# A change to a kernel

A Trainium2 kernel in Tile for eight cores. Each change is traced through the code before it is run; then its result is given, and at the end why.

## The inputs

From the reference program:

~~~python
D_MODEL = 1024
BATCH = 1
SEQ = 256
DEPTH = 1
HEAD_DIM = 64
A_HEADS = 8
B_HEADS = 8
N_SELF_HEADS = A_HEADS + B_HEADS
W_A = A_HEADS * HEAD_DIM
W_B = B_HEADS * HEAD_DIM
MOBA_BLOCK = 256
MOBA_TOPK = 3
MOBA_Q_CHUNK = 64
Q_BLOCK = 128
DSA_KV_RANK = 256
IDX_HEADS = 8
IDX_DIM = 32
DSA_TOPK = 256
REL_BUCKETS = 32
REL_MAX_DIST = 128
X_HEADS = 4
W_X = X_HEADS * HEAD_DIM
MEM_LEN = 256
N_GROUPS = 4
EXPERTS_PER_GROUP = 8
N_EXPERTS = N_GROUPS * EXPERTS_PER_GROUP
EXPERT_TOPK = 2
D_EXPERT = 512
MOE_BLOCK = 256
EPS = 1e-6
NEG = -1e30
OFF_AQ = 0
OFF_AK = OFF_AQ + W_A
OFF_AV = OFF_AK + W_A
OFF_BQ = OFF_AV + W_A
OFF_CKV = OFF_BQ + W_B
OFF_IQ = OFF_CKV + DSA_KV_RANK
OFF_IK = OFF_IQ + IDX_HEADS * IDX_DIM
OFF_IW = OFF_IK + IDX_DIM
OFF_GA = OFF_IW + IDX_HEADS
OFF_GB = OFF_GA + D_MODEL
IN_COLS = OFF_GB + D_MODEL
kernel_name = 'hybrid_moba_dsa_hmoe_block'
~~~

The reference program's inputs, by name, type and shape, before any split over the cores:

~~~text
x: bfloat16 [1, 256, 1024]
mem: bfloat16 [1, 256, 1024]
rel_bias: bfloat16 [32, 16]
final_norm: bfloat16 [1024]
norm_mix: bfloat16 [1, 1024]
w_in: bfloat16 [1, 1024, 4648]
ckv_norm: bfloat16 [1, 256]
w_uk: bfloat16 [1, 256, 512]
w_uv: bfloat16 [1, 256, 512]
w_oa: bfloat16 [1, 512, 1024]
w_ob: bfloat16 [1, 512, 1024]
w_out: bfloat16 [1, 1024, 1024]
norm_x: bfloat16 [1, 1024]
mem_norm: bfloat16 [1, 1024]
wq_x: bfloat16 [1, 1024, 256]
wk_x: bfloat16 [1, 1024, 256]
wv_x: bfloat16 [1, 1024, 256]
wo_x: bfloat16 [1, 256, 1024]
norm_moe: bfloat16 [1, 1024]
w_group: bfloat16 [1, 1024, 4]
b_group: bfloat16 [1, 4]
w_router: bfloat16 [1, 1024, 32]
b_router: bfloat16 [1, 32]
w1: bfloat16 [1, 32, 1024, 512]
w3: bfloat16 [1, 32, 1024, 512]
w2: bfloat16 [1, 32, 512, 1024]
~~~

## The kernel

This version passes the check below. Parts that the changes do not touch are left out, as marked.

~~~python
import math
import numpy as np
import ml_dtypes
from concourse import mybir
import concourse.bass as bass
DBG = None
EPS = 1e-6
BF = mybir.dt.bfloat16
F32 = mybir.dt.float32
OP = mybir.AluOpType
ACTF = mybir.ActivationFunctionType
AX = mybir.AxisListType.X
NEG = -1e30
def input_shard_spec():
    e = (None, ("core_a", "core_b", "hbm"), None, None)
    return {"w1": e, "w3": e, "w2": e, "mem": (None, ("core_a", "core_b", "hbm"), None)}
def _t5(dist):
    n = np.maximum(dist, 0)
    nf = np.maximum(n, 1).astype(np.float32)
    large = 16 + (np.log(nf / np.float32(16)) / math.log(8) * 16).astype(np.int32)
    return np.where(n < 16, n, np.minimum(large, 31))
def _consts():
# ... lines 23 to 34 left out
    f["BM2"] = bm2
    f["M32"] = (np.arange(128)[:, None] % 32 == np.arange(128)[None, :] % 32).astype(np.float32)
    f["iota32p"] = np.tile(np.arange(1, 33, dtype=np.float32), (128, 1))
    f["iota32"] = np.tile(np.arange(32, dtype=np.float32), (128, 1))
# ... lines 39 to 48 left out
    for j in range(512):
        if d[j] >= 0:
            oh[int(bk[j]), j] = 1
        else:
            oh[32, j] = NEG
    def pack(dct, dt):
        off, o = {}, 0
        for k, v in dct.items():
            off[k] = (o, v.shape[1])
            o += v.shape[1]
        return np.concatenate(list(dct.values()), 1).astype(dt), off
    return pack(f, np.float32), pack(b, ml_dtypes.bfloat16), oh.astype(ml_dtypes.bfloat16)
def kernel(tc, ins, outs):
    nc = tc.nc
# ... lines 63 to 67 left out
    tt = np.arange(256)
    cm_np = np.where(tt[None, :] <= tt[:, None], 0.0, NEG).astype(np.float32)
    cm_d = nc.inline_tensor(cm_np, name="cm")
    RG = [list(range(8))]
    def dbg(n, ap):
        if DBG is not None:
            DBG(n, ap)
    with tc.sbuf_pool(name="sb", bufs=1) as pool, tc.psum_pool(name="ps", bufs=8) as pp, tc.tile_pool(
        name="dr", bufs=1, space=bass.MemoryType.DRAM
    ) as dp:
        def T(shape, dt, name, tag=None, bufs=1):
            if tag is None:
                return pool.tile(shape, dt, name=name)
            return pool.tile(shape, dt, name=name, tag=tag, bufs=bufs)
        def PS(n, dt=F32):
            p = pp.tile([128, 512], F32, name=n, tag="b", bufs=8)
            return p if dt is F32 else p.bitcast(dt)
        def mm(out, lhsT, rhs, start, stop, tp=None):
            t_.matmul(out, lhsT, rhs, start=start, stop=stop, tile_position=tp, skip_group_check=True)
        r_ck = T([128, 8, 128], BF, "r_ck")
        r_k = T([128, 8, 32], F32, "r_k")
# ... lines 89 to 98 left out
        r_P2 = T([128, 2, 1024], BF, "r_P2")
        s.preload_act_table_set("natural_log_exp_and_others")
        chain = []
        def ld(dst, src, cap=768):
# ... lines 103 to 108 left out
            if i >= 0:
                tc.add_manual_dep(
# ... lines 111 to 116 left out
        def wv(k, *idx):
            w = ins[k][0]
            for a in idx:
                w = w[a]
            return w.rearrange("(c p) f -> p c f", p=128)
        pid = nc.sync.partition_id()
        pidv = nc.vector.partition_id()
# ... lines 124 to 153 left out
        CM = T([32, 256], F32, "CM")
# ... lines 155 to 158 left out
        ld(x[:], ins["x"][0].rearrange("(a q) f -> q a f", q=128), 9999)
        wck = T([128, 8, 256], BF, "wck", "wck", 1)
        ld(wck[:], win[:, :, 2048:2304], 9999)
        for a in range(2):
            nc.sync.dma_start(out=CM[a * 16 : a * 16 + 16, :], in_=cm_d[bass.ds(pid * 16 + a * 128, 16), :])
# ... lines 164 to 169 left out
        def cfx(k):
            o, n = cfo[k]
            return cf[:, o : o + n]
        def cbx(k):
            o, n = cbo[k]
            return cb[:, o : o + n]
        ident, identb = cfx("ident"), cbx("identb")
        ms_cm = tc.manual_schedule()
# ... lines 178 to 183 left out
        with cc_cm as cc, ms_cm:
            sem = list(cc.sems)
            def xchg(i, dst, src, sizes=None, **kw):
                dst = dst[:]
                inc = cc.remote_dma_broadcast_einops(dst, src, remote_sem=sem[i], sizes=sizes, **kw)
                cc.wait_inc(sem[i], inc, acquire=[dst])
            def warm(n):
                pw_ = PS("pwarm")
                for _ in range(n):
                    mm(pw_[:], onesb[:], onesb[:].unsqueeze(1).to_broadcast([128, 4, 128]), True, True)
            def rsq(out, in_, scale=1.0):
                n = out.shape[0]
                s.activation(out, in_, ACTF.Ln, bias=c_eps[0:n, 0:1], scale=scale)
                s.activation(out, out, ACTF.Exp, scale=-0.5)
            def sigm(out, z):
                s.activation(z, z, ACTF.Exp, scale=-1.0)
                s.activation(z, z, ACTF.Ln, bias=c_eps[:, 1:2])
                s.activation(out, z, ACTF.Exp, scale=-1.0)
            def bc(ap, shape, d):
                return ap.unsqueeze(d).to_broadcast(shape)
            pg = PS("pg", BF)
            t_.transpose(pg[:, 0:8], gr0[:], identb[0:8, 0:8])
# ... lines 206 to 224 left out
            gd = dp.tile([128, 2, 384], BF, name="gd")
            pus = []
            for j in range(2):
                pu = PS("pu")
                mm(pu[:, 0:384], relc[:, j, :], OHt[:, 0:384], True, True)
                pus.append(pu)
            prbo = PS("prbo")
            mm(prbo[:, 0:32], rso[:].to_broadcast([32, 128]), ident[0:32, 0:32], True, True)
            rBo = T([128, 32], F32, "rBo")
            s.copy(rBo[:], prbo[:, 0:32])
# ... lines 235 to 247 left out
            def tok(ap):
                return ap.rearrange("p (a r q) -> p a r q", a=2, r=8)
            xs = T([128, 8, 2, 256], BF, "xs", "xs", 1)
            pxs = []
            def x_tr(b2):
                px = PS("px", BF)
                for b in range(2):
                    for a in range(2):
                        t_.transpose(
                            px[:, b * 256 + a * 128 : b * 256 + a * 128 + 128],
                            x[:, a, (b2 * 2 + b) * 128 : (b2 * 2 + b) * 128 + 128],
                            identb,
                        )
                pxs.append(px)
            def x_hi(B):
                s.mul(xs[:, B, 0, :], pxs[B // 2][:, B % 2 * 256 : B % 2 * 256 + 256], gT0[:, B : B + 1])
            def x_lo(B):
                pv = pxs[B // 2][:, B % 2 * 256 : B % 2 * 256 + 256]
                v.scalar_tensor_tensor(xs[:, B, 1, :], pv, gT0[:, B : B + 1], xs[:, B, 0, :], OP.mult, OP.subtract)
            def x_lop(B):
                pv = pxs[B // 2][:, B % 2 * 256 : B % 2 * 256 + 256]
                xf = T([128, 256], F32, f"xf{B}", "t1", 8)
                s.mul(xf[:], pv, gT0[:, B : B + 1])
                g.tensor_tensor(xs[:, B, 1, :], xf[:], xs[:, B, 0, :], OP.subtract)
            pq = PS("pq")
# ... lines 273 to 295 left out
            for h in range(4):
                for c in range(2):
                    o = (h + c) % 4 * 32
                    mm(pS[c][o : o + 32, 0:256], qi[h * 32 : h * 32 + 32, c, :], kv_[h * 32 : h * 32 + 32], True, True, (h * 32, o))
            v.tensor_scalar(rr[:, 0, :], pS[0][:, 0:256], 0.0, wc[:, 0:1], OP.max, OP.mult)
            v.tensor_scalar(rr[:, 1, :], pS[1][:, 0:256], 0.0, wc[:, 1:2], OP.max, OP.mult)
# ... lines 302 to 314 left out
            for c in range(2):
                for i in range(16):
                    b, hl = i // 2, i % 2
                    mm(pc[:, c * 32 : c * 32 + 32], wck[:, b, c * 128 : c * 128 + 128], xso[:, b, hl, :], i == 0, i == 15)
            for B in range(4, 8):
                x_hi(B)
# ... lines 321 to 379 left out
            wq = T([128, 8, 296], BF, "wq", "wi")[:, :, 0:256]
            wox = T([128, 2, 1024], BF, "wox", "wck")
            for i in range(2):
                ld(wq[:, i * 4 : i * 4 + 4], wv("wq_x")[:, i * 4 : i * 4 + 4])
# ... lines 384 to 390 left out
            for b in range(8):
                mm(pqq[0:64, 0:256], wh[:, b, 0:64], xs[:, b, 0, :], b == 0, b == 7, (0, 0))
                mm(pqq[64:128, 0:256], wh[:, b, 192:256], xs[:, b, 0, :], b == 0, False, (0, 64))
            for b in range(8):
                mm(pkk[0:64, 0:256], wh[:, b, 64:128], xs[:, b, 0, :], b == 0, b == 7, (0, 0))
# ... lines 396 to 400 left out
            k = T([128, 256], F32, "k")
            s.mul(qf[0:64, :], pqq[0:64, 0:256], 0.125)
            s.copy(kf[0:64, :], pkk[0:64, 0:256])
            g.tensor_tensor(tok(qa[:]), tok(qf[0:64, :]), rB[0:64], OP.mult)
# ... lines 405 to 413 left out
            def gate_mm(j, lo=0, hi=16):
                if lo == 0:
                    pgas[j] = PS("pga")
                for i in range(lo, hi):
                    b, hl = i % 8, i // 8
                    mm(pgas[j][:, 0:256], wg[:, j, b, :], xs[:, b, hl, :], i == 0, i == 15)
            def gate_z(j):
                z = T([128, 256], F32, f"z{j}", "t1", 8)
                v.tensor_tensor(tok(z[:]), tok(pgas[j][:, 0:256]), rB, OP.mult)
                v.tensor_scalar(z[:], z[:], -44.0, None, OP.max)
                zs.append(z)
            def gate_act(j):
                sigm(gg[:, j], zs[j][:])
# ... lines 427 to 436 left out
            for a in range(2):
                mm(prs[:, a : a + 1], rrow[:, a * 128 : a * 128 + 128], ones[0:1, 0:1], True, True)
            rstd = T([128, 2], F32, "rstd")
            s.copy(rstd[:], prs[:, 0:2])
            for a in range(2):
                s.mul(vA[:, a, :], pva[:, a * 64 : a * 64 + 64], rstd[:, a : a + 1])
            for b in range(8):
                mm(pqq[64:128, 0:256], wh[:, b, 192:256], xs[:, b, 1, :], False, b == 7, (0, 64))
            v.tensor_tensor(tok(q[64:128, :]), tok(pqq[64:128, 0:256]), rB[64:128], OP.mult)
            ckv4 = r_ck[:].rearrange("p r (c l a q) -> p c l a r q", c=2, l=2, a=2)
            for i in range(4):
                c, hl = i // 2, i % 2
                mm(pkk[64:128, 0:256], wu[:, c, 0:64], ckv4[:, c, hl], i == 0, i == 3, (0, 64))
            s.mul(k[64:128, :], pkk[64:128, 0:256], 0.125)
            xchg(4, r_M, mk[:], **AP16)
            s_O = T([128, 2, 256], BF, "s_O")
            pls = {}
            for a in (1, 0):
                n = 128 * (a + 1)
                pl = pls[0, a] = PS("pl")
                mm(pl[:, 0:n], identb, toe[:, 0, a, 0:n], True, False)
                mm(pl[:, 0:n], qa[:, a * 128 : a * 128 + 128], ka[:, 0:n], False, True)
            for a in (1, 0):
                n = 128 * (a + 1)
                pl = pls[1, a] = PS("pl")
                mm(pl[:, 0:n], identb, toe[:, 1, a, 0:n], True, False)
                mm(pl[:, 0:n], q[64:128, a * 128 : a * 128 + 128], k[64:128, 0:n], False, False)
            Ps = {}
            def sm_max(j, a):
                n = 128 * (a + 1)
                pl = pls[j, a]
                nm = T([128, 1], F32, f"nm{j}{a}")
                v.tensor_reduce(nm[:], pl[:, 0:n], AX, OP.max, negate=True)
                P = T([128, 256], BF if j == 0 else F32, f"P{j}{a}", "P", 2)
                sm = T([128, 1], F32, f"sm{j}{a}")
                s.activation(P[:, 0:n], pl[:, 0:n], ACTF.Exp, bias=nm[:], accum_out=sm[:])
                Ps[j, a] = (P, sm)
            def sm_norm(j, a):
                P, sm = Ps[j, a]
                n = 128 * (a + 1)
                v.reciprocal(sm[:], sm[:])
                v.tensor_scalar(P[:, 0:n], P[:, 0:n], sm[:], None, OP.mult)
            PTs = {}
            def sm_tr(j, a):
                dt = BF if j == 0 else F32
                P, _ = Ps[j, a]
                if j not in PTs:
                    PTs[j] = T([128, 2, 256], dt, f"PT{j}", "t2", 4)
                pt = PS("pt", dt)
                n = 128 * (a + 1)
                for b in range(a + 1):
                    t_.transpose(pt[:, b * 128 : b * 128 + 128], P[:, b * 128 : b * 128 + 128], identb if j == 0 else ident)
                (s.copy if j == 0 else v.tensor_copy)(
                    PTs[j][:, 0 : a + 1, a * 128 : a * 128 + 128], pt[:, 0:n].rearrange("p (b t) -> p b t", b=a + 1)
                )
            def pv_out(j):
                sl = slice(64 * j, 64 * j + 64)
                vv = vA if j == 0 else vB
                po = PS("po")
                mm(po[sl, 0:256], vv[:, 0, :], PTs[j][:, 0, :], True, False, (0, 64 * j))
                mm(po[sl, 128:256], vv[:, 1, :], PTs[j][:, 1, 128:256], False, True, (0, 64 * j))
                s.copy(s_O[sl, 0], po[sl, 0:256])
                if j == 1:
                    v.tensor_tensor(s_O[sl, 1], po[sl, 0:256], s_O[sl, 0], OP.subtract)
                    src, dst = s_O[sl].rearrange("p l t -> p (l t)"), r_O[sl].rearrange("p r l t -> p r (l t)")
                else:
                    src, dst = s_O[sl, 0], r_O[sl, :, 0]
                xchg((1, 5)[j], dst, src, repeat="R p f -> S p R f")
# ... lines 505 to 510 left out
            for a in (1, 0):
                n = 128 * (a + 1)
                mm(pls[1, a][:, 0:n], identb, r_M[:, a, 0:n], False, True)
            gate_mm(0, 8, 16)
            sm_norm(0, 1)
# ... lines 516 to 548 left out
            def mem_v():
                pvt = PS("pvt", BF)
                for l in range(2):
                    for c in range(2):
                        t_.transpose(pvt[0:32, (l * 2 + c) * 128 : (l * 2 + c) * 128 + 128], vhl[:, l, c, :], identb)
                s_vm = T([32, 512], BF, "s_vm")
                s.copy(s_vm[:], pvt[0:32, 0:512])
                xchg(3, r_vm, s_vm[:], **AP16)
            def moe_w(k, e, tag=None, load=True):
                shape = [128, 8, 512] if k != "w2" else [128, 4, 1024]
                w = T(shape, BF, f"{k}_{e}", tag)
                for c in range(8 if load else 0):
                    if k == "w2":
                        c, n = c // 2, slice(c % 2 * 512, c % 2 * 512 + 512)
                    else:
                        n = slice(0, 512)
                    ld(w[:, c, n], wv(k, e)[:, c, n], 832)
                return w
            W1, W3, W2 = [None] * 4, [None] * 4, [None] * 4
            W1[0], W3[0] = moe_w("w1", 0), moe_w("w3", 0)
            W1[1], W3[1] = moe_w("w1", 1), moe_w("w3", 1)
            W2[0] = moe_w("w2", 0, "xs")
            W2[1] = moe_w("w2", 1, "wkv")
            W1[2], W3[2] = moe_w("w1", 2), moe_w("w3", 2)
            pkm = PS("pkm")
            mm(pkm[:, 128:160], rmo[:].to_broadcast([32, 128]), ident[0:32, 0:32], True, True)
            rmB = T([128, 32], F32, "rmB")
            s.copy(rmB[:], pkm[:, 128:160])
            psA, psB = PS("psA"), PS("psB")
            for h in range(8):
                mm(psA[:, 0:256], WOc[0:64, h, :], r_O[0:64, h, 0, :], h == 0, h == 7)
            for i in range(16):
                h, hl = i % 8, i // 8
                mm(psB[:, 0:256], WOc[64:128, h, :], r_O[64:128, h, hl, :], i == 0, i == 15)
            m = T([128, 256], F32, "m", "t1", 8)
            mB = T([128, 256], F32, "mB", "t1", 8)
            s_m = T([128, 8, 2, 2, 16], BF, "s_m")
            v.tensor_tensor(m[:], psA[:, 0:256], gg[:, 0], OP.mult)
            v.tensor_tensor(mB[:], psB[:, 0:256], gg[:, 1], OP.mult)
            v.tensor_tensor(m[:], m[:], mB[:], OP.add)
            mv = m[:].rearrange("p (a s q) -> p a s q", a=2, s=8)
            hi = s_m[:, :, 0].rearrange("p s a q -> p a s q")
            s.copy(hi, mv)
            v.tensor_tensor(s_m[:, :, 1].rearrange("p s a q -> p a s q"), mv, hi, OP.subtract)
            xchg(14, r_m, s_m[:].rearrange("p s l a q -> p s (l a q)"), rearrange="R p S f -> S p R f")
            for c in range(4):
                for i in range(16):
                    b, hl = i // 2, i % 2
                    mm(pkm[:, c * 32 : c * 32 + 32], wkv[:, b, c * 128 : c * 128 + 128], mos[:, b, hl, :], i == 0, i == 15)
            s_kv = T([128, 4, 32], F32, "s_kv")
            v.tensor_tensor(s_kv[:], pkm[:, 0:128].rearrange("p (c t) -> p c t", c=4), bc(rmB[:], [128, 4, 32], 1), OP.mult)
            xchg(2, r_km, s_kv[:, 0:2].rearrange("p c t -> p (c t)"), repeat="R p f -> S p R f")
            vhl = T([128, 2, 2, 32], BF, "vhl")
            g.tensor_copy(vhl[:, 0], s_kv[:, 2:4])
            g.tensor_tensor(vhl[:, 1], s_kv[:, 2:4], vhl[:, 0], OP.subtract)
            W1[3] = moe_w("w1", 3, "WO0")
            def resid(w, src, nk, prev, out, go, nm, div):
                xg = T([128, 8, 32], F32, "xg" + nm, "t1", 8)
                xgs = T([128, 8, 2, 32], BF, "xgs" + nm, "xgs", 1)
                sq = T([128, 8, 32], F32, "sq" + nm, "t1", 8)
                pr = PS("pr")
                for hf in range(2):
                    H = slice(hf * 4, hf * 4 + 4)
                    p1 = PS("p1")
                    for nb in range(4):
                        n = (hf * 4 + nb) * 128
                        for i in range(2 * nk):
                            kb, hl = i // 2, i % 2
                            mm(p1[:, nb * 32 : nb * 32 + 32], w[kb // 4][:, kb % 4, n : n + 128], src[:, kb, hl * 32 : hl * 32 + 32], i == 0, i == 2 * nk - 1)
                    v.tensor_tensor(out[:, H], p1[:, 0:128].rearrange("p (b t) -> p b t", b=4), prev[:, H], OP.add)
                    s.activation(sq[:, H], out[:, H], ACTF.Square, scale=1.0 / 32)
                    v.tensor_tensor(xg[:, H], out[:, H], bc(gT[:, go + hf * 4 : go + hf * 4 + 4], [128, 4, 32], 2), OP.mult)
                    v.tensor_copy(xgs[:, H, 0, :], xg[:, H])
                    v.tensor_tensor(xgs[:, H, 1, :], xg[:, H], xgs[:, H, 0, :], OP.subtract)
                    sr = T([128, 32], F32, "sr" + nm)
                v.tensor_reduce(sr[:], sq[:].rearrange("p b t -> p t b"), AX, OP.add)
                mm(pr[:, 0:32], ones[:], sr[:], True, True)
                rb = T([128, 32], F32, "rb" + nm)
                rsq(rb[:], pr[:, 0:32])
                return xg, xgs, sr, rb
            x1 = T([128, 8, 32], F32, "x1")
            _, xgs, _, rb1 = resid(wot, r_m, 8, xoT, x1, 8, "1", None)
            W3[3] = moe_w("w3", 3, "wout0")
            W2[2] = moe_w("w2", 2, "WO1", False)
            W2[3] = moe_w("w2", 3, "wout1", False)
            for nh in range(2):
                for e in (2, 3):
                    for c in range(4):
                        H = slice(nh * 512, nh * 512 + 512)
                        ld(W2[e][:, c, H], wv("w2", e)[:, c, H], 832)
            dbg("x1", x1[:])
            mem_v()
            pqx = PS("pqx")
            for c in range(2):
                for i in range(16):
                    b, hl = i // 2, i % 2
                    mm(pqx[:, c * 32 : c * 32 + 32], wq[:, b, c * 128 : c * 128 + 128], xgs[:, b, hl, :], i == 0, i == 15)
            qx = T([128, 2, 32], F32, "qx")
            v.tensor_tensor(qx[:], pqx[:, 0:64].rearrange("p (c t) -> p c t", c=2), bc(rb1[:], [128, 2, 32], 1), OP.mult)
            QX = T([128, 2, 2, 32], F32, "QX")
            v.tensor_tensor(
                QX[:], bc(qx[:], [128, 2, 2, 32], 2), cfx("BM2").unsqueeze(1).unsqueeze(3).to_broadcast([128, 2, 2, 32]), OP.mult
            )
            plx = PS("plx")
            kmv = r_km[:].rearrange("p r (c a q) -> p c a r q", c=2, a=2)
            for c in range(2):
                mm(plx[c * 64 : c * 64 + 64, 0:256], QX[:, c].rearrange("p h t -> p (h t)"), kmv[:, c], True, True, (0, c * 64))
            nmx = T([128, 1], F32, "nmx")
            v.tensor_reduce(nmx[:], plx[:, 0:256], AX, OP.max, negate=True)
            PX = T([128, 256], BF, "PX")
            smx = T([128, 1], F32, "smx")
            s.activation(PX[:], plx[:, 0:256], ACTF.Exp, bias=nmx[:], accum_out=smx[:])
            v.reciprocal(smx[:], smx[:])
            v.tensor_scalar(PX[:], PX[:], smx[:], None, OP.mult)
            ptx = PS("ptx", BF)
            PXT = T([128, 2, 128], BF, "PXT")
            for a in range(2):
                t_.transpose(ptx[:, a * 128 : a * 128 + 128], PX[:, a * 128 : a * 128 + 128], identb)
            v.tensor_copy(PXT[:], ptx[:, 0:256].rearrange("p (a q) -> p a q", a=2))
            pxo2 = PS("pxo2")
            for h in range(4):
                o = pxo2[(h % 2) * 64 : (h % 2) * 64 + 64, (h // 2) * 32 : (h // 2) * 32 + 32]
                for i in range(4):
                    a, hl = i // 2, i % 2
                    mm(o, r_vm[:, a, hl * 256 + h * 64 : hl * 256 + h * 64 + 64], PXT[:, a, h * 32 : h * 32 + 32], i == 0, i == 3, (0, (h % 2) * 64))
            xos = T([128, 2, 2, 32], BF, "xos")
            pv2 = pxo2[:, 0:64].rearrange("p (c t) -> p c t", c=2)
            v.tensor_copy(xos[:, :, 0, :], pv2)
            v.tensor_tensor(xos[:, :, 1, :], pv2, xos[:, :, 0, :], OP.subtract)
            x2 = T([128, 8, 32], F32, "x2", "xoT", 1)
            xg2, hgs, sq2, rb2 = resid([wox], xos[:].rearrange("p c l t -> p c (l t)"), 2, x1, x2, 24, "2", None)
            dbg("x2", x2[:])
            hb = T([128, 8, 32], BF, "hb")
            v.tensor_tensor(hb[:], xg2[:], bc(rb2[:], [128, 8, 32], 1), OP.mult)
            plr = PS("plr")
            for i in range(16):
                b, hl = i // 2, i % 2
                mm(plr[0:32, 0:36], hgs[:, b, hl, :], wr[:, b, :], i == 0, i == 15)
            mm(plr[0:32, 40:41], sq2[:], ones[:, 0:1], True, True)
            ph = PS("ph", BF)
            for b in range(8):
                t_.transpose(ph[0:32, b * 128 : b * 128 + 128], hb[:, b, :], identb)
            rc2 = T([32, 1], F32, "rc2")
            rsq(rc2[:], plr[0:32, 40:41])
            v.scalar_tensor_tensor(lg[:, 0:4], plr[0:32, 0:4], rc2[:], rbias[:, 0:4], OP.mult, OP.add)
            le = T([32, 32], F32, "le")
            v.scalar_tensor_tensor(le[:], plr[0:32, 4:36], rc2[:], rbias[:, 4:36], OP.mult, OP.add)
            g8 = T([32, 8], F32, "g8")
            i8 = T([32, 8], mybir.dt.uint32, "i8")
            v.max(g8[:], lg[:])
            v.max_index(i8[:], g8[:], lg[:])
            ng = T([32, 1], F32, "ng")
            v.tensor_scalar(ng[:], g8[:, 0:1], -1.0, None, OP.mult)
            ge = T([32, 8], F32, "ge")
            gs = T([32, 1], F32, "gs")
            s.activation(ge[:, 0:4], lg[:, 0:4], ACTF.Exp, bias=ng[:], accum_out=gs[:])
            s_H = T([32, 1024], BF, "s_H")
            s.copy(s_H[:, 0:512], ph[0:32, 0:512])
            gif = T([32, 1], F32, "gif")
            v.tensor_copy(gif[:], i8[:, 0:1])
            oh = T([32, 4], F32, "oh")
            v.tensor_scalar(oh[:], cfx("iota32")[0:32, 0:4], gif[:], -1e30, OP.not_equal, OP.mult)
            lev = le[:].rearrange("p (g e) -> p g e", g=4)
            v.tensor_tensor(lev, lev, bc(oh[:], [32, 4, 8], 2), OP.add)
            e8 = T([32, 8], F32, "e8")
            j8 = T([32, 8], mybir.dt.uint32, "j8")
            v.max(e8[:], le[:])
            v.max_index(j8[:], e8[:], le[:])
            ne = T([32, 1], F32, "ne")
            v.tensor_scalar(ne[:], e8[:, 0:1], -1.0, None, OP.mult)
            ee = T([32, 2], F32, "ee")
            es_ = T([32, 1], F32, "es_")
            s.activation(ee[:], e8[:, 0:2], ACTF.Exp, bias=ne[:], accum_out=es_[:])
            s.copy(s_H[:, 512:1024], ph[0:32, 512:1024])
            xchg(6, r_H, s_H[:], **AP16)
            jf = T([32, 2], F32, "jf")
            v.tensor_copy(jf[:], j8[:, 0:2])
            v.tensor_tensor(es_[:], es_[:], gs[:], OP.mult)
            v.reciprocal(es_[:], es_[:])
            v.tensor_scalar(ee[:], ee[:], es_[:], None, OP.mult)
            gt = T([32, 2, 32], F32, "gt")
            for j in range(2):
                v.tensor_scalar(gt[:, j, :], cfx("iota32")[0:32, :], jf[:, j : j + 1], ee[:, j : j + 1], OP.is_equal, OP.mult)
            s_G = T([32, 32], F32, "s_G")
            v.tensor_tensor(s_G[:], gt[:, 0], gt[:, 1], OP.add)
            xchg(7, r_G, s_G[:], **AP16)
            px2 = PS("px2")
            for b in range(8):
                c = b // 2
                mm(px2[c * 32 : c * 32 + 32, b % 2 * 128 : b % 2 * 128 + 128], x2[:, b, :], ident, True, True, (0, c * 32))
            x2q = T([128, 256], F32, "x2q")
            s.copy(x2q[:], px2[:, 0:256])
            g4 = r_G[:, :, bass.ds(pidv * 4, 4)]
            indb = T([128, 2, 4], BF, "indb")
            v.tensor_scalar(indb[:], g4, 0.0, None, OP.is_gt)
            warm(14)
            ppos = PS("ppos")
            mm(ppos[:, 0:8], cbx("U"), indb[:].rearrange("p a e -> p (a e)"), True, False)
            mm(ppos[:, 4:8], onesb[:], indb[:, 0, :], False, True)
            pos1 = T([128, 8], F32, "pos1")
            v.scalar_tensor_tensor(pos1[:], ppos[:, 0:8], 1.0, indb[:].rearrange("p a e -> p (a e)"), OP.add, OP.mult)
            warm(2)
            s_P = T([128, 2, 1024], BF, "s_P", "wh", 1)
            cms = []
            def rounds():
                inda = T([128, 2, 32], BF, "inda")
                v.tensor_scalar(inda[:], r_G[:], 0.0, None, OP.is_gt)
                pcn = PS("pcn")
                mm(pcn[0:1, 0:64], onesb[:, 0:1], inda[:].rearrange("p a e -> p (a e)"), True, True)
                cnt = T([1, 64], F32, "cnt")
                v.tensor_copy(cnt[:], pcn[0:1, 0:64])
                v.tensor_tensor(cnt[:, 0:32], cnt[:, 0:32], cnt[:, 32:64], OP.add)
                cmx = T([1, 1], F32, "cmx")
                v.tensor_reduce(cmx[:], cnt[:, 0:32], AX, OP.max)
                cmi = T([1, 1], mybir.dt.int32, "cmi")
                v.tensor_copy(cmi[:], cmx[:])
                cms.append(cmi)
            gws = []
            sg = T([128, 512], F32, "sg", "t2", 4)
            def moe_round(first):
                Sel = T([128, 8, 32], BF, "Sel", "Sel")
                v.tensor_tensor(Sel[:], bc(cfx("iota32p"), [128, 8, 32], 1), bc(pos1[:], [128, 8, 32], 2), OP.is_equal)
                if first:
                    gw = T([128, 8], F32, "gw")
                    v.tensor_copy(gw[:].rearrange("p (a e) -> p a e", a=2), g4)
                    gws.append(gw)
                SelW = T([128, 8, 32], BF, "SelW", "SelW")
                g.tensor_tensor(SelW[:], Sel[:], bc(gws[0][:], [128, 8, 32], 2), OP.mult)
                XT = T([128, 8, 128], BF, "XT", "x", 1)
                for b2 in range(2):
                    pX = PS("pX")
                    for b in range(4):
                        for a in range(2):
                            mm(
                                pX[:, b * 128 : b * 128 + 128],
                                r_H[:, a, (b2 * 4 + b) * 128 : (b2 * 4 + b) * 128 + 128],
                                Sel[:, a * 4 : a * 4 + 4, :].rearrange("p e k -> p (e k)"),
                                a == 0,
                                a == 1,
                            )
                    eng = s.copy if b2 % 2 else v.tensor_copy
                    eng(XT[:, b2 * 4 : b2 * 4 + 4, :], pX[:].rearrange("p (b k) -> p b k", b=4))
                pG = PS("pG", BF)
                for a in range(2):
                    t_.transpose(pG[:, a * 128 : a * 128 + 128], SelW[:, a * 4 : a * 4 + 4, :].rearrange("p e k -> p (e k)"), identb)
                if first:
                    rounds()
                Gt = T([128, 256], BF, "Gt", "Gt")
                s.copy(Gt[:], pG[:, 0:256])
                pys = [PS("py0"), PS("py1")]
                act = T([128, 512], BF, "act", "act")
                actT = T([128, 4, 128], BF, "actT", "actT")
                Y = T([128, 1024], BF, "Y", "wck", 1)
                def ffn1(h, W):
                    pz = PS("pz")
                    for b in range(8):
                        for e in range(4):
                            mm(pz[e * 32 : e * 32 + 32, 0:256], XT[:, b, e * 32 : e * 32 + 32], W[e][:, b, h * 256 : h * 256 + 256], b == 0, b == 7, (0, e * 32))
                    return pz
                def gate(h, pz1, pz3):
                    H = slice(h * 256, h * 256 + 256)
                    s.activation(sg[:, H], pz1[:, 0:256], ACTF.Silu)
                    v.tensor_tensor(act[:, H], sg[:, H], pz3[:, 0:256], OP.mult)
                def act_tr(h):
                    pA = PS("pA", BF)
                    for fb in range(2):
                        t_.transpose(pA[:, fb * 128 : fb * 128 + 128], act[:, (h * 2 + fb) * 128 : (h * 2 + fb) * 128 + 128], identb)
                    v.tensor_copy(actT[:, h * 2 : h * 2 + 2, :], pA[:, 0:256].rearrange("p (f k) -> p f k", f=2))
                def ffn2(nh, fbs):
                    for fb in fbs:
                        for e in range(4):
                            mm(pys[nh][e * 32 : e * 32 + 32, :], actT[:, fb, e * 32 : e * 32 + 32], W2[e][:, fb, nh * 512 : nh * 512 + 512], fb == 0, fb == 3, (0, e * 32))
                def y_out(nh):
                    for q in range(2):
                        n = nh * 512 + q * 256
                        (s.copy if q else v.tensor_copy)(Y[:, n : n + 256], pys[nh][:, q * 256 : q * 256 + 256])
                def combine(nh):
                    H = slice(nh * 512, nh * 512 + 512)
                    pos_ = [PS("pout"), PS("pout")]
                    for a in range(2):
                        mm(pos_[a][:], Gt[:, a * 128 : a * 128 + 128], Y[:, H], True, True)
                    for a in range(2):
                        if first:
                            (s.copy if a else v.tensor_copy)(s_P[:, a, H], pos_[a][:])
                        else:
                            v.tensor_tensor(s_P2[:, a, H], s_P2[:, a, H], pos_[a][:], OP.add)
                    if first:
                        inc = 0
                        for a in range(2):
                            inc += cc.remote_dma_broadcast_einops(r_P[:, a, H], s_P[:, a, H], remote_sem=sem[8 + 3 * nh], rearrange="R (S p) f -> S (R p) f")
                        cc.wait_inc(sem[8 + 3 * nh], inc, acquire=[r_P[:, :, H]])
                z = [ffn1(0, W1), ffn1(0, W3)]
                gate(0, *z)
                z = [ffn1(1, W1), ffn1(1, W3)]
                gate(1, *z)
                act_tr(0)
                ffn2(0, (0, 1))
                act_tr(1)
                ffn2(0, (2, 3))
                y_out(0)
                ffn2(1, (0, 1, 2))
                combine(0)
                ffn2(1, (3,))
                y_out(1)
                combine(1)
            s.preload_act_table_set("silu_and_others")
            moe_round(True)
            nmax = nc.values_load(cms[0][0:1, 0:1], min_val=0, max_val=256)
            s_P2 = T([128, 2, 1024], BF, "s_P2", "wg", 1)
            def tail(ss):
                s.preload_act_table_set("natural_log_exp_and_others")
                x3 = T([128, 256], F32, "x3")
                sq3 = T([128, 256], F32, "sq3", "t1", 8)
                s_F = T([128, 129], F32, "s_F")
                s_Fb, r_Fb = s_F.bitcast(BF), r_F.bitcast(BF)
                for hf in range(2):
                    p3 = PS("p3")
                    sl = slice(hf * 64, hf * 64 + 64)
                    for a in range(2):
                        for c in (hf * 2, hf * 2 + 1):
                            mm(p3[c * 32 : c * 32 + 32, 0:256], cbx("Es")[:, a * 32 : a * 32 + 32], r_P[:, a, c * 256 : c * 256 + 256], a == 0, a == 1, (0, c * 32))
                    v.tensor_tensor(x3[sl], p3[sl, 0:256], x2q[sl], OP.add)
                    s.activation(sq3[sl], x3[sl], ACTF.Square, scale=1.0 / 32, accum_out=s_F[sl, 128:129])
                    v.tensor_tensor(s_Fb[sl, 0:256], x3[sl], fnB[sl], OP.mult)
                    inc = 0
                    for c in (hf * 2, hf * 2 + 1):
                        inc += cc.remote_dma_broadcast_einops(
                            r_F[:, :, c, :], s_F[c * 32 : c * 32 + 32, :], remote_sem=sem[ss[hf]], **AP16
                        )
                    cc.wait_inc(sem[ss[hf]], inc, acquire=[r_F[:, :, hf * 2 : hf * 2 + 2, :]])
                rs3 = T([128, 2], F32, "rs3")
                v.tensor_reduce(rs3[:], r_F[:, :, :, 128], AX, OP.add)
                rsq(rs3[:], rs3[:])
                ov = outs[0][0].rearrange("(a q) f -> q a f", q=128)
                oF = T([128, 2, 4, 256], BF, "oF", "wg", 1)
                for hf in range(2):
                    H = slice(hf * 2, hf * 2 + 2)
                    v.tensor_scalar(oF[:, 0, H], r_Fb[:, 0, H, 0:256], rs3[:, 0:1], None, OP.mult)
                    s.mul(oF[:, 1, H], r_Fb[:, 1, H, 0:256], rs3[:, 1:2])
                    for a in range(2):
                        (s if a and hf else nc.sync).dma_start(
                            out=ov[:, a, hf * 512 : hf * 512 + 512], in_=oF[:, a, H].rearrange("p c f -> p (c f)")
                        )
            with tc.If(nmax > 32, preferred_fallthrough_block=False) as more:
                v.memset(s_P2[:], 0.0)
                with tc.For_i(32, nmax, 32):
                    v.tensor_scalar(pos1[:], pos1[:], -32.0, None, OP.add)
                    moe_round(False)
                inc = 0
                for a in range(2):
                    inc += cc.remote_dma_broadcast_einops(r_P2[:, a, :], s_P2[:, a, :], remote_sem=sem[16], rearrange="R (S p) f -> S (R p) f")
                cc.wait_inc(sem[16], inc, acquire=[r_P2[:]])
                p4 = PS("p4")
                for c in range(4):
                    for a in range(2):
                        mm(p4[c * 32 : c * 32 + 32, 0:256], cbx("Es")[:, a * 32 : a * 32 + 32], r_P2[:, a, c * 256 : c * 256 + 256], a == 0, a == 1, (0, c * 32))
                v.tensor_tensor(x2q[:], x2q[:], p4[:, 0:256], OP.add)
                tail((17, 18))
            with more.Else():
                tail((10, 12))
~~~

## The check

Each version is built for the chip and then run in the instruction-level simulator with its race detector on. The run must end, and the outputs must be finite and agree with the reference within bounds. A version can fail by a data race, a semaphore race, a deadlock, NaN or inf, wrong values, a read of memory that it has not written, or a refusal by the build. The simulator fills memory that was never written with NaN and refuses most reads of bytes that still belong to an earlier tile. Tile gives a tile its slot at its first write; tiles of one tag take their slots in the order in which the code first writes them, while other ready work may be reordered; a deadlock over slots is found when the kernel is built.

## Change 1, to the kernel above

~~~diff
--- before.py
+++ after.py
@@ -763,18 +763,22 @@
                 cmi = T([1, 1], mybir.dt.int32, "cmi")
                 v.tensor_copy(cmi[:], cmx[:])
                 cms.append(cmi)
+            Sel = T([128, 8, 32], BF, "Sel", "Sel")
+            SelW = T([128, 8, 32], BF, "SelW", "SelW")
+            XT = T([128, 8, 128], BF, "XT", "x", 1)
+            Gt = T([128, 256], BF, "Gt", "Gt")
+            act = T([128, 512], BF, "act", "act")
+            actT = T([128, 4, 128], BF, "actT", "actT")
+            Y = T([128, 1024], BF, "Y", "wck", 1)
             gws = []
             sg = T([128, 512], F32, "sg", "t2", 4)
             def moe_round(first):
-                Sel = T([128, 8, 32], BF, "Sel", "Sel")
                 v.tensor_tensor(Sel[:], bc(cfx("iota32p"), [128, 8, 32], 1), bc(pos1[:], [128, 8, 32], 2), OP.is_equal)
                 if first:
                     gw = T([128, 8], F32, "gw")
                     v.tensor_copy(gw[:].rearrange("p (a e) -> p a e", a=2), g4)
                     gws.append(gw)
-                SelW = T([128, 8, 32], BF, "SelW", "SelW")
                 g.tensor_tensor(SelW[:], Sel[:], bc(gws[0][:], [128, 8, 32], 2), OP.mult)
-                XT = T([128, 8, 128], BF, "XT", "x", 1)
                 for b2 in range(2):
                     pX = PS("pX")
                     for b in range(4):
@@ -793,12 +797,7 @@
                     t_.transpose(pG[:, a * 128 : a * 128 + 128], SelW[:, a * 4 : a * 4 + 4, :].rearrange("p e k -> p (e k)"), identb)
                 if first:
                     rounds()
-                Gt = T([128, 256], BF, "Gt", "Gt")
                 s.copy(Gt[:], pG[:, 0:256])
-                pys = [PS("py0"), PS("py1")]
-                act = T([128, 512], BF, "act", "act")
-                actT = T([128, 4, 128], BF, "actT", "actT")
-                Y = T([128, 1024], BF, "Y", "wck", 1)
                 def ffn1(h, W):
                     pz = PS("pz")
                     for b in range(8):
@@ -814,11 +813,11 @@
                     for fb in range(2):
                         t_.transpose(pA[:, fb * 128 : fb * 128 + 128], act[:, (h * 2 + fb) * 128 : (h * 2 + fb) * 128 + 128], identb)
                     v.tensor_copy(actT[:, h * 2 : h * 2 + 2, :], pA[:, 0:256].rearrange("p (f k) -> p f k", f=2))
-                def ffn2(nh, fbs):
+                def ffn2(pys, nh, fbs):
                     for fb in fbs:
                         for e in range(4):
                             mm(pys[nh][e * 32 : e * 32 + 32, :], actT[:, fb, e * 32 : e * 32 + 32], W2[e][:, fb, nh * 512 : nh * 512 + 512], fb == 0, fb == 3, (0, e * 32))
-                def y_out(nh):
+                def y_out(pys, nh):
                     for q in range(2):
                         n = nh * 512 + q * 256
                         (s.copy if q else v.tensor_copy)(Y[:, n : n + 256], pys[nh][:, q * 256 : q * 256 + 256])
@@ -841,22 +840,24 @@
                 gate(0, *z)
                 z = [ffn1(1, W1), ffn1(1, W3)]
                 gate(1, *z)
-                act_tr(0)
-                ffn2(0, (0, 1))
-                act_tr(1)
-                ffn2(0, (2, 3))
-                y_out(0)
-                ffn2(1, (0, 1, 2))
-                combine(0)
-                ffn2(1, (3,))
-                y_out(1)
-                combine(1)
+                def second():
+                    pys = [PS("py0"), PS("py1")]
+                    act_tr(0)
+                    ffn2(pys, 0, (0, 1))
+                    act_tr(1)
+                    ffn2(pys, 0, (2, 3))
+                    y_out(pys, 0)
+                    ffn2(pys, 1, (0, 1, 2))
+                    combine(0)
+                    ffn2(pys, 1, (3,))
+                    y_out(pys, 1)
+                    combine(1)
+                return second
             s.preload_act_table_set("silu_and_others")
-            moe_round(True)
+            second = moe_round(True)
             nmax = nc.values_load(cms[0][0:1, 0:1], min_val=0, max_val=256)
             s_P2 = T([128, 2, 1024], BF, "s_P2", "wg", 1)
             def tail(ss):
-                s.preload_act_table_set("natural_log_exp_and_others")
                 x3 = T([128, 256], F32, "x3")
                 sq3 = T([128, 256], F32, "sq3", "t1", 8)
                 s_F = T([128, 129], F32, "s_F")
@@ -884,16 +885,21 @@
                 for hf in range(2):
                     H = slice(hf * 2, hf * 2 + 2)
                     v.tensor_scalar(oF[:, 0, H], r_Fb[:, 0, H, 0:256], rs3[:, 0:1], None, OP.mult)
-                    s.mul(oF[:, 1, H], r_Fb[:, 1, H, 0:256], rs3[:, 1:2])
+                    if hf:
+                        v.tensor_scalar(oF[:, 1, H], r_Fb[:, 1, H, 0:256], rs3[:, 1:2], None, OP.mult)
+                    else:
+                        s.mul(oF[:, 1, H], r_Fb[:, 1, H, 0:256], rs3[:, 1:2])
                     for a in range(2):
                         (s if a and hf else nc.sync).dma_start(
                             out=ov[:, a, hf * 512 : hf * 512 + 512], in_=oF[:, a, H].rearrange("p c f -> p (c f)")
                         )
             with tc.If(nmax > 32, preferred_fallthrough_block=False) as more:
+                second()
                 v.memset(s_P2[:], 0.0)
                 with tc.For_i(32, nmax, 32):
                     v.tensor_scalar(pos1[:], pos1[:], -32.0, None, OP.add)
-                    moe_round(False)
+                    moe_round(False)()
+                s.preload_act_table_set("natural_log_exp_and_others")
                 inc = 0
                 for a in range(2):
                     inc += cc.remote_dma_broadcast_einops(r_P2[:, a, :], s_P2[:, a, :], remote_sem=sem[16], rearrange="R (S p) f -> S (R p) f")
@@ -905,4 +911,6 @@
                 v.tensor_tensor(x2q[:], x2q[:], p4[:, 0:256], OP.add)
                 tail((17, 18))
             with more.Else():
+                s.preload_act_table_set("natural_log_exp_and_others")
+                second()
                 tail((10, 12))
~~~

### Trace

1. The diff, in order.
 - `Sel`, `SelW`, `XT`, `Gt`, `act`, `actT` and `Y` become one tile each, made before `moe_round`. Tags, shapes and dtypes stay the same.
 - `pys` moves into `second()` and is passed to `ffn2` and `y_out` (PSUM tag `b`, 8 slots).
 - `moe_round` stops after `gate(1, *z)` and returns `second`, which holds `act_tr`, `ffn2`, `y_out` and `combine`.
 - `second()` is traced twice, first in the `If` and in the `Else`. It uses `s_P`, `r_P`, `sem[8]` and `sem[11]`.
 - The loop calls `moe_round(False)()`.
 - The table preload leaves `tail`: it goes after the loop in the `If`, and before `second()` in the `Else`.
 - For `hf == 1`, the second `oF` half moves from `s.mul` to `v.tensor_scalar`.

2. Names and closures. `second` reads `act`, `actT`, `Gt`, `Y`, `W2`, `first`, `combine` and `act_tr`. The closure from `moe_round(True)` keeps `first=True` even when traced after `moe_round(False)` has made its own closure. So the first round writes `s_P` and sends, while loop rounds add into `s_P2`. `pys` is an argument in every call. No name is left unbound.

3. Would one tile per tag have been necessary, and does it close the slot question? The order traced is the first half, `second()` in the `If`, loop rounds, then `second()` in the `Else`. If a loop round made a new `Gt` at bufs 1, the first `Gt` would still have a reader in the `Else`, and the new one would wait for it. With the hoist, loop rounds write the same `Gt`, `act` and `SelW`, so no second tile asks for those slots. `pos1` is already a tile written outside and rewritten in the loop. The slot cycle closes on the hoisted lines.

4. Data carried over the branch. In the `Else`, `act_tr(0)` reads `act[:, 0:256]`, written by `gate(0)` before the branch; `act_tr(1)` reads columns 256 to 511 from `gate(1)`. `combine` reads `Gt`, written by `s.copy(Gt[:], pG[:, 0:256])` before the branch. The loop's overwrites of `act` and `Gt` are in the `If` only, so no path lets them run before the `Else`'s read. In the `If`, `second()` stands ahead of the loop, so the first-round values are used before the overwrite.

5. Tiles first written inside a branch by the SBUF copies in `second()`: `actT`, `Y`, `s_P`. Their first write in code is in the `If`, and the `Else` writes them again. Could the `Else` read unwritten bytes? `act_tr` writes `actT` blocks 0 and 1 before `ffn2(pys, 0, (0, 1))`, then blocks 2 and 3 before fbs 2 and 3. `y_out(pys, 0)` writes `Y` 0:512 before `combine(0)`, and `y_out(pys, 1)` writes 512:1024 before `combine(1)`. `s_P[:, a, H]` is written just before its send. Each path writes what it reads. `Y` follows `wox` in tag `wck`; `wox` was last read by `resid([wox], ...)`, whose result reaches the MoE through `hb`, `s_H`, `r_H` and `XT`, so that reader is done before the branch.

6. PSUM. In `second()` the live tiles are `py0`, `py1`, one `pA` at a time and two `pout`. At `combine(0)`, `py0` has been copied, `py1` is open with fbs 0 to 2, and two `pout` are live: four of 8 at most with a recent `pA`. `py1` spans fb 0 to 3 with `start` at fb 0; `pout` tiles are other banks, so their `first_mm` does not clear its bits. The four experts write quadrants 0, 32, 64 and 96 of one bank, which the Trainium skill treats as separate zero regions. In the first half, two pairs of `pz` plus `pX` and `pG` use rotated slots, each evacuated before reuse. No bank is held from the first half into a branch. This closes.

7. Semaphores. On either path the first round runs `combine(0)` and `combine(1)` once: `inc` sums two broadcasts into `sem[8]`, then two into `sem[11]`. A loop round has `first=False` and sends nothing. Do both branches ever execute? `nmax` comes from `inda` over all of `r_G`, the gates of all 256 tokens and 32 experts, so every core counts the same maximum and takes the same side. At run time each semaphore thus gets one set of increments and meets one wait.

8. A remaining doubt on the same lines: `tail` is given `(17, 18)` and `(10, 12)`, separate numbers per branch, while `second()` uses 8 and 11 in both. If `wait_inc` summed its target over traced calls, the `Else` would wait for twice what arrives. The printed lines do not show how `wait_inc` forms its target, and the Trainium skill does not say. The executed counts match one wait, so nothing printed turns this into a fault; it stays the main risk.

9. Remote destination. `r_P[:, a, H]` is written by all cores and read in `tail` after `wait_inc(..., acquire=[r_P[:, :, H]])`. Both sends and both waits precede `tail` on each path. In the `If`, loop rounds use `s_P2` and `r_P2`, so `s_P` is not overwritten while its send runs. Clear.

10. Activation tables. The Trainium skill says that a function missing from the active set writes wrong values, and that copy is in every set. The first half uses `Silu` under `silu_and_others`. In the `Else` the new load precedes `second()`, whose ScalarE work is only `s.copy`; `tail` then uses `Square`, `Ln` and `Exp` under the natural-log set. In the `If`, loop rounds need `Silu`, and the load comes after the loop and before `tail`. All uses match.

11. Loop trips. With `nmax = 70`, the trips are 32 and 64. Each subtracts 32 from `pos1`, rebuilds `Sel` and runs both halves. Trip 2 overwrites `actT` and `Y` after trip 1 read them; the back edge is a full barrier by default and the tiles are tracked. `s_P2` is zeroed before trip 1. With `nmax = 33` there is one trip; with 32 the `Else` runs. No index changes.

12. The `oF` change. `v.tensor_scalar(oF[:, 1, H], r_Fb[:, 1, H, 0:256], rs3[:, 1:2], None, OP.mult)` takes SBUF bf16 in and out with a `[128, 1]` fp32 scalar, the form already used for half 0. The ScalarE DMA that reads it now depends on VectorE rather than ScalarE, and Tile supplies that wait. The product is unchanged.

13. Weighing. Data, slots, banks and tables close. The riskiest new access is the pair of sends and waits on `sem[8]` and `sem[11]` traced in both branches; a shared `nmax` and `if first:` give one executed set per core. The remaining risk is in how the wait target is counted across branches, which would hang the `Else`. The forecast is a pass, with moderate confidence.

Verdict before the run: it passes the check (chance of passing: 62 in 100).

### Result

The version passed the check.

## Why change 1 passed

A near version deadlocked:

~~~text
concourse.bass_interp.DeadlockException: Deadlock detected!
Tile pX_1713 (needed by I-1695, BassTileLoopBlock from kernel.py::899) is waiting for a slot of tag 'b' of pool 'ps' (bufs=8); only 2 of that tag's slots are held (by py0_1475, py1_1476), but this control-flow block can't start until as many are free as its body uses.
If the tiles on a line above must be live at the same time, raise bufs= for their tag or give some of them another tag.
Core 0, ins I-1935, InstLoadActFuncSet from kernel.py::902 deadlocked waiting for instruction I-1695, BassTileLoopBlock from kernel.py::899 to start in instruction I-1935
[cut]
~~~

From that version to this one (the hunks that bear on the fault; one other is left out):

~~~diff
--- before.py
+++ after.py
@@ -764,8 +764,14 @@
                 v.tensor_copy(cmi[:], cmx[:])
                 cms.append(cmi)
+            Sel = T([128, 8, 32], BF, "Sel", "Sel")
+            SelW = T([128, 8, 32], BF, "SelW", "SelW")
+            XT = T([128, 8, 128], BF, "XT", "x", 1)
+            Gt = T([128, 256], BF, "Gt", "Gt")
+            act = T([128, 512], BF, "act", "act")
+            actT = T([128, 4, 128], BF, "actT", "actT")
+            Y = T([128, 1024], BF, "Y", "wck", 1)
             gws = []
             sg = T([128, 512], F32, "sg", "t2", 4)
             def moe_round(first):
-                Sel = T([128, 8, 32], BF, "Sel", "Sel")
                 v.tensor_tensor(Sel[:], bc(cfx("iota32p"), [128, 8, 32], 1), bc(pos1[:], [128, 8, 32], 2), OP.is_equal)
                 if first:
@@ -773,7 +779,5 @@
                     v.tensor_copy(gw[:].rearrange("p (a e) -> p a e", a=2), g4)
                     gws.append(gw)
-                SelW = T([128, 8, 32], BF, "SelW", "SelW")
                 g.tensor_tensor(SelW[:], Sel[:], bc(gws[0][:], [128, 8, 32], 2), OP.mult)
-                XT = T([128, 8, 128], BF, "XT", "x", 1)
                 for b2 in range(2):
                     pX = PS("pX")
@@ -794,10 +798,5 @@
                 if first:
                     rounds()
-                Gt = T([128, 256], BF, "Gt", "Gt")
                 s.copy(Gt[:], pG[:, 0:256])
-                pys = [PS("py0"), PS("py1")]
-                act = T([128, 512], BF, "act", "act")
-                actT = T([128, 4, 128], BF, "actT", "actT")
-                Y = T([128, 1024], BF, "Y", "wck", 1)
                 def ffn1(h, W):
                     pz = PS("pz")
@@ -843,13 +842,14 @@
                 gate(1, *z)
                 def second():
+                    pys = [PS("py0"), PS("py1")]
                     act_tr(0)
-                    ffn2(0, (0, 1))
+                    ffn2(pys, 0, (0, 1))
                     act_tr(1)
-                    ffn2(0, (2, 3))
-                    y_out(0)
-                    ffn2(1, (0, 1, 2))
+                    ffn2(pys, 0, (2, 3))
+                    y_out(pys, 0)
+                    ffn2(pys, 1, (0, 1, 2))
                     combine(0)
-                    ffn2(1, (3,))
-                    y_out(1)
+                    ffn2(pys, 1, (3,))
+                    y_out(pys, 1)
                     combine(1)
                 return second
~~~

The likeliest break was the split itself: once `second()` runs inside the `If` and the `Else`, a tile made in `moe_round`, first written in the `If` and last used in the `Else` keeps its slot across the loop. The near version had that. Its `pys = [PS("py0"), PS("py1")]` stood in `moe_round`, so `py0_1475` and `py1_1476` held two of the eight slots of tag `b` while the loop block waited. The message states the rule: the block "can't start until as many are free as its body uses". Tile `pX_1713` waited for a slot, and the `InstLoadActFuncSet` waited for the block. The one hunk left out must hold the new `pys` parameter of `ffn2` and `y_out`, since their calls change, so the arms are the same in both versions and the holders' last use is the `second()` in the `Else`, traced after the loop.

Here `pys = [PS("py0"), PS("py1")]` is the first line of `second()`, so each branch makes its own pair, and the `If` pair is last read by `y_out(pys, 1)`, before the loop.

Of the seven one-slot SBUF tiles, `act`, `actT`, `Gt` and `Y` follow the same logic. `act` and `Gt` are written before the branch and read in the `Else`; made once outside, the loop rewrites the same tiles and asks for no slot. The near version's message, as far as it is printed, names only tag `b`; no run that hoists the SBUF tiles without moving `pys` is shown.

The sends in both arms hold because `wait_inc` only declares a count, and a dependent inside an arm waits for that arm's count.

On a chip. No chip run of this version is shown, and a pass in the simulator leaves that open.

The trace in hindsight. The forecast was right. Step 3 closes the SBUF slots with the hoist and step 6 the banks with "No bank is held from the first half into a branch", though neither counts what the loop block needs free at its start. The doubt in step 8 about `wait_inc` summing its target is settled by the declared-count rule per arm, and by the pass.

Step 6's "four of 8 at most with a recent `pA`" holds: the `pout` matmuls read `Y`, which is written by the copies that end `py0`, so `py1`, two `pout` and at most a `pA` are left. Step 9 is wrong in one detail: loop rounds add into `s_P2` only, and `r_P2` is sent to once, after the loop; `s_P` is untouched there all the same. Step 11's "nmax = 70" trips, 32 and 64, recount correctly. Step 7's counts hold: two pushes per slot, one set on the executed path.

To carry over. When a round is split so that its second half runs in both arms of a branch and a loop stands in one arm, check each tile made in the first half: one last used in the later arm holds its slot while the loop block waits for as many free slots as its body uses.
